# A change to a kernel

A Trainium2 kernel in raw Bass. Each change is traced through the code before it is run; then its result is given, and at the end why.

## The inputs

From the reference program:

~~~python
D_MODEL = 2048
BATCH = 1
SEQ = 512
DEPTH = 1
GLA_HEADS = 4
GLA_KEY_WIDTH = D_MODEL // 2
GLA_VAL_WIDTH = D_MODEL
GLA_DK = GLA_KEY_WIDTH // GLA_HEADS
GLA_DV = GLA_VAL_WIDTH // GLA_HEADS
GLA_GATE_RANK = 16
GLA_GATE_NORMALIZER = 16.0
GLA_CHUNK = 64
CONV_CHANNELS = D_MODEL
CONV_KERNEL = 31
PEER_HEADS = 8
PEER_N_KEYS = 128
PEER_N_EXPERTS = PEER_N_KEYS * PEER_N_KEYS
PEER_DKEY = 256
PEER_HALF = PEER_DKEY // 2
PEER_TOPK = 16
PEER_TOKEN_BLOCK = 128
EPS = 1e-6
IN_SIZES = (GLA_KEY_WIDTH, GLA_KEY_WIDTH, GLA_VAL_WIDTH, GLA_VAL_WIDTH,
            GLA_GATE_RANK, GLA_GATE_RANK, 2 * CONV_CHANNELS, D_MODEL, D_MODEL)
IN_WIDTH = 2 * GLA_KEY_WIDTH + 2 * GLA_VAL_WIDTH + 2 * GLA_GATE_RANK + 2 * CONV_CHANNELS + 2 * D_MODEL
kernel_name = "hybrid_gla_conformer_peer_encoder"
_drawn_inputs = setup_inputs
def setup_inputs(seed: int = 0) -> dict:
    key = jax.random.key(seed)
    ks = jax.random.split(key, 24)
    L, D = DEPTH, D_MODEL
    def nrm(k, shape, scale):
        return jax.random.normal(k, shape, jnp.float32) * scale
    return {
        "x": nrm(ks[0], (BATCH, SEQ, D), 1.0),
        "norm1_g": 1.0 + nrm(ks[1], (L, D), 0.02),
        "w_in": nrm(ks[2], (L, D, IN_WIDTH), D ** -0.5),
        "gla_gk_fwd_w": nrm(ks[3], (L, GLA_GATE_RANK, GLA_KEY_WIDTH), GLA_GATE_RANK ** -0.5),
        "gla_gk_fwd_b": nrm(ks[4], (L, GLA_KEY_WIDTH), 0.1),
        "gla_gk_bwd_w": nrm(ks[5], (L, GLA_GATE_RANK, GLA_KEY_WIDTH), GLA_GATE_RANK ** -0.5),
        "gla_gk_bwd_b": nrm(ks[6], (L, GLA_KEY_WIDTH), 0.1),
        "gla_onorm_g": 1.0 + nrm(ks[7], (L, GLA_HEADS, GLA_DV), 0.02),
        "gla_w_o": nrm(ks[8], (L, GLA_VAL_WIDTH, D), GLA_VAL_WIDTH ** -0.5),
        "conv_w": nrm(ks[9], (L, CONV_KERNEL, CONV_CHANNELS), CONV_KERNEL ** -0.5),
        "conv_b": nrm(ks[10], (L, CONV_CHANNELS), 0.01),
        "conv_ln_g": 1.0 + nrm(ks[11], (L, CONV_CHANNELS), 0.02),
        "conv_ln_b": nrm(ks[12], (L, CONV_CHANNELS), 0.01),
        "conv_w_pw2": nrm(ks[13], (L, CONV_CHANNELS, D), CONV_CHANNELS ** -0.5),
        "w_out": nrm(ks[14], (L, D, D), D ** -0.5),
        "norm2_g": 1.0 + nrm(ks[15], (L, D), 0.02),
        "peer_w_q": nrm(ks[16], (L, D, PEER_HEADS * PEER_DKEY), D ** -0.5),
        "peer_keys": nrm(ks[17], (L, PEER_HEADS, 2, PEER_N_KEYS, PEER_HALF), PEER_HALF ** -0.5),
        "peer_u": nrm(ks[18], (L, PEER_N_EXPERTS, D), D ** -0.5),
        "peer_v": nrm(ks[19], (L, PEER_N_EXPERTS, D), PEER_HEADS ** -0.5),
        "final_norm_g": 1.0 + nrm(ks[20], (D,), 0.02),
    }
def setup_inputs(seed=0):
    import zlib
    import numpy as np
    out = dict(_drawn_inputs(seed))
    spreads = {}
    factors = {'gla_gk_fwd_b': 3.084,
     'gla_gk_bwd_b': 3.06,
     'gla_onorm_g': 46.358,
     'conv_b': 4.042,
     'conv_ln_g': 40.974,
     'conv_ln_b': 80.518,
     'final_norm_g': 23.715,
     'norm2_g': 15.858}
    for name, (base, spread) in spreads.items():
        noise = np.random.default_rng([zlib.crc32(name.encode()), seed]).standard_normal(out[name].shape)
        drawn = base * np.exp(spread * noise) if base else spread * noise
        out[name] = __import__('jax').numpy.asarray(drawn.astype(out[name].dtype))
    for name, factor in factors.items():
        out[name] = (out[name] * factor).astype(out[name].dtype)
    return out
~~~

## The kernel

This version passes the check below. Parts that the changes do not touch are left out, as marked.

~~~python
import concourse.bass as bass
from concourse import mybir
from contextlib import ExitStack
import numpy as np
P = 128
F32 = mybir.dt.float32
U32 = mybir.dt.uint32
I32 = mybir.dt.int32
ALU = mybir.AluOpType
ACT = mybir.ActivationFunctionType
AX = mybir.AxisListType
D = 2048
T = 512
KT = D // P
# ... lines 15 to 23 left out
PH = 8
NK = 128
TOP = 16
# ... lines 27 to 34 left out
T1 = T - P
# ... lines 36 to 39 left out
TN = T1 - PAD
# ... lines 41 to 52 left out
SB_MA1 = SB_OG1 + 32
SB_MA1_LAST = SB_MA1 + 36
SB_GB1 = SB_MA1_LAST + 8
SB_PW1 = SB_GB1 + 16
SB_OUT1 = SB_PW1 + 16
SB_WQ1 = SB_OUT1 + 16
SB_MA2 = SB_WQ1 + 2 * PH
SB_MB2 = SB_MA2 + 32
SB_OUT2 = SB_MB2 + 32
SB_WQ2 = SB_OUT2 + 16
# ... lines 63 to 71 stand in the diff
GB_AT = 79
XC_AT, SQUARE_AT = 84, 85
RSTD_AT, ROOT_AT, RECIP_AT = 89, 89, 90
SCALE1_AT, SILU1_AT = 91, 91
PW_AT = 95
SCALE2_AT, SILU2_AT = 96, 97
RES1_AT = (103, 105, 107, 109)
# ... lines 79 to 91 stand in the diff
GATE_OUT_AT = 12
SCORES_AT = 13
SUMS_AT, ROOTS_AT, SCALE_AT = 9, 12, 14
QUERY_FROM, QUERY_STEP = 4, 4
class Chain:
    def __init__(self, eng, sem):
        self.eng, self.sem, self.n = eng, sem, 0
    def enter(self):
        self.start = self.n
    def leave(self):
        self.wait()
        self.eng.sem_inc(self.sem, self.start - self.n)
# ... lines 104 to 112 left out
def hold(eng, sem, value, passed):
    eng.wait_ge(sem, value)
    eng.sem_inc(passed, 1)
def hybrid_block(nc, x, x_t, col_rows, w_in, w_v, w_ga, w_gb, w_gk, gk_f_w, gk_b_w, onorm_g, w_o, w_oq, w_pw2, w_pwq, w_out, norm2_g, w_q,
# ... lines 117 to 120 left out
    with ctx:
        def sb(name, shape, dt=F32):
            return ctx.enter_context(nc.sbuf_tensor(name, shape, dt))
        def sem(name):
            return ctx.enter_context(nc.semaphore(name))
        def view(t, off, *shape):
            n = 1
            for s in shape:
                n *= s
            a = t[:, off:off + n]
            if len(shape) == 2:
                a = a.rearrange("p (a b) -> p a b", b=shape[1])
            elif len(shape) == 3:
                a = a.rearrange("p (a b c) -> p a b c", b=shape[1], c=shape[2])
            return a
        arena_h = sb("arena_h", [P, KT * T])
# ... lines 137 to 154 stand in the diff
        x2 = view(arena_o, 0, KT, T)
        cv = view(arena_c, 0, KT, T)
        h2 = view(arena_c, 0, KT, T)
        sq_x = view(arena_c, 0, KT, T)
        rstd_x = view(arena_c, SG, T)
        wgk = view(arena_c, SG + T, KT, 32 + RANK)
        o_ = [0]
        def take(*shape):
            n = 1
            for d in shape:
# ... lines 165 to 187 left out
        gbc_o = take(D)
        gkw = take(DK)
        glow = take(T)
        assert o_[0] <= SG, o_[0]
        sig0 = view(arena_c, RU, 2, 2, GL)
        upad0 = view(arena_c, RU + 600, 2, P + 2 * PAD)
        sigm0 = view(arena_c, RU + 1024, 2, 512)
        tmp0 = view(arena_c, RU + 4096, 512)
        mg0 = view(arena_c, RU + 6144, 4, 512)
        rstd0 = view(arena_c, RU + 1792, P)
        root0 = view(arena_c, RU + 1920, P)
        mgT0 = view(arena_c, RU + 2048, KT, P)
        sq0 = view(arena_c, RU + 4096, KT, P)
        junk0 = view(arena_c, RU + 6144, KT, P)
        s_0 = cv[:, :, P:2 * P].rearrange("p (c h) n -> p c h n", h=PH)
        u_keep = gate_all[:, 16:31, :].rearrange("p u k -> p (u k)").rearrange("p (t r) -> p t r", r=PAD)
        u_next = idx_all[:, 16:31, :].rearrange("p u k -> p (u k)").rearrange("p (t r) -> p t r", r=PAD).bitcast(F32)
        upad1 = view(arena_c, SG, 2, T1 + 2 * PAD)
        sig1 = view(arena_c, SG + 828, 2, T1)
        sigm1 = view(arena_c, SG + 1596, 2, P)
        sqr1 = view(arena_c, SG, 2, T1)
        rstd1 = view(arena_c, SG + 768, T1)
        tmp1 = view(arena_c, SG + 1200, 2, P)
        sgb1 = view(arena_c, MG, KT, P)
        mgT1 = hT[:, :, 0:P]
        qh1 = view(arena_c, SG + 1596, 2, P)
        s_1 = view(arena_c, MG, 2, PH, NK)
        sigm2 = view(arena_c, SG + 1200, 2, T2)
        mgT2 = hT[:, :, 0:T2]
        h2T2 = view(arena_h, 2 * D, KT, T2)
        gbc2_2 = view(arena_h, D, D)
        junk2 = view(arena_h, 0, KT, P)
# ... lines 220 to 230 stand in the diff
        def topk_work(at, n, **more):
            w, o = {}, at
            for name, shape, kind in (
                    ("vals", (2 * n, TOP), F32), ("s_rep0", (NK,), F32), ("s_rep1", (NK,), F32),
                    ("best", (n, TOP), F32),
                    ("pa", (n, TOP), F32), ("pb", (n, TOP), F32), ("ia", (n, TOP), F32), ("ib", (n, TOP), F32),
                    ("idxf", (2 * n, TOP), F32), ("ee", (n, TOP), F32), ("es", (n,), F32),
                    ("idx_u", (2 * n, TOP), U32), ("pos_u", (n, TOP), U32), ("pos_a", (n, TOP), U32),
                    ("pos_b", (n, TOP), U32)):
                w[name] = view(arena_c, o, *shape)
                if kind == U32:
                    w[name] = w[name].bitcast(U32)
# ... lines 243 to 246 left out
        work_00, end = topk_work(MG + 1280, 1, cand=view(arena_c, MG + 768, TOP * TOP),
                                 cand2=view(arena_c, MG + 1024, TOP * TOP),
                                 onehot=view(arena_c, MG + 1792, 1, TOP, TOP))
        assert end <= MG + 1792
        REST = PH - 1
        def spare(t, off, *shape):
            n = int(np.prod(shape))
            a = cv[:, 8 + t, 2 * P + off:2 * P + off + n]
            return a.rearrange("p (a b) -> p a b", b=shape[1]) if len(shape) == 2 else a
        half = REST * TOP
        work_0 = dict(vals=spare(0, 0, 2 * REST, TOP), s_rep=(spare(1, 0, NK), spare(1, NK, NK)),
# ... lines 258 to 260 left out
                      idx_u=spare(6, 0, 2 * REST, TOP).bitcast(U32), pos_u=spare(7, 0, REST, TOP).bitcast(U32),
                      pos_a=spare(7, half, REST, TOP).bitcast(U32),
                      pos_b=view(arena_c, MG + 256, REST, TOP).bitcast(U32),
                      cand=work_00["cand"], cand2=work_00["cand2"],
                      onehot=cv[:, 0:REST, 2 * P:4 * P].rearrange("p h (a b) -> p h a b", b=TOP))
        work_1, end = topk_work(SG, 1, cand=view(arena_c, SG + 600, TOP * TOP),
                                cand2=view(arena_c, SG + 856, TOP * TOP),
                                onehot=view(arena_c, SG + 856, 1, TOP, TOP))
        assert end <= SG + 600
        work_2, end = topk_work(SG, NB2, cand=view(arena_c, MG + 512, TOP * TOP),
                                cand2=view(arena_c, MG + 768, TOP * TOP),
# ... lines 272 to 285 stand in the diff
        act_g2 = view(arena_h, 2 * D + 544, 2, TOP)
        act_w2 = view(arena_h, 2 * D + 576, 2, TOP)
        gbc_f = view(arena_h, 3 * D, D)
        sq_f = view(arena_c, MG + 2048, KT, P)
        y_last = view(arena_h, 0, D)
        ps = [ctx.enter_context(nc.psum_tensor(f"bank{n}", [P, 512], F32)) for n in range(8)]
        const_step = sem("const_step")
        consts = sem("consts")
        x_in = [sem(f"x_in{b}") for b in range(NB)]
        cols_in = sem("cols_in")
# ... lines 296 to 347 left out
        ln0, ln1 = ({what: sem(f"ln{n}_{what}")
                     for what in ("sum", "xc", "sq", "ms", "root", "scaled", "act")}
                    for n in range(2))
        ln0["added"] = sem("ln0_added")
# ... lines 352 to 362 left out
        n2_h = sem("n2_h")
        n2_tr = sem("n2_tr")
        n2_ev = sem("n2_ev")
        keys_in = sem("keys_in")
        pq_mm = sem("pq_mm")
        pq_ev = sem("pq_ev")
        s_mm = sem("s_mm")
        s_ev = sem("s_ev")
        sm_in = sem("sm_in")
# ... lines 372 to 378 stand in the diff
        w_ready = sem("w_ready")
        diag1_ready = sem("diag1_ready")
        mix1_free = sem("mix1_free")
        idx2_ready = sem("idx2_ready")
        uv_ready = [sem(f"uv_ready{s}") for s in range(SLOTS)]
        dotted2 = sem("dotted2")
        uv_used = sem("uv_used")
        act2_done = sem("act2_done")
        diag_ready = sem("diag_ready")
# ... lines 388 to 407 left out
        def _(sp):
# ... lines 409 to 463 left out
            for half in range(2):
                part = slice(half * (D // 2), (half + 1) * (D // 2))
                sp.wait_ge(fin_y, NB + half)
                sp.dma_start(out_d[NB - 1][:, part], y_last[:, part]).then_inc(out_done, 16)
            sp.wait_ge(out_done, 16 * (NB + 1))
        @block.gpsimd
        def _(pool):
            G = nc.gpsimd
            G.memset(ident[:], 0.0).then_inc(const_step, 1)
# ... lines 473 to 479 stand in the diff
                            pattern=[[1, P]], channel_multiplier=-1).then_inc(consts, 1)
            G.memset(reset, 1.0).then_inc(const_step, 1)
            pool.wait_ge(const_step, 3)
            G.memset(reset.rearrange("p (c t) -> p c t", t=P)[:, :, 0:1], 0.0).then_inc(consts, 1)
            G.iota(iota_i[:], pattern=[[1, TOP]], base=0, channel_multiplier=0).then_inc(const_step, 1)
            pool.wait_ge(const_step, 4)
            G.tensor_copy(iota16[:], iota_i[:]).then_inc(consts, 1)
            for U in range(2 * PH):
                pool.wait_ge(idx_ready, U + 1)
# ... lines 489 to 500 stand in the diff
                with pool.Fori(0, PH // 2) as i:
                    for m in range(2):
                        hold(pool, idx_sem, i * 2 + (idx_first + m + 1), pool_passed)
                        for k in range(TOP):
                            n = m * TOP + k
                            at = bass.IndirectOffsetOnAxis(ap=idx[:, m, k:k + 1], axis=0)
                            hold(pool, uv_used, i * 2 * TOP + (first + n + 1), pool_passed)
                            s = n % SLOTS
                            pool.indirect_dma_start(out=uv_row[s], out_offset=None, in_=uv_tab, in_offset=at)\
                                .then_inc(uv_ready[s], 16)
            pair_gathers(idx_ready, idx_cur, 2 * PH, 0)
            pair_gathers(idx2_ready, idx_cur2, 0, PH * TOP)
        @block.scalar
        def _(act):
# ... lines 515 to 517 left out
            for c in range(4):
                act.wait_ge(x_in[c], 16)
                A(sq_x[:, 4 * c:4 * c + 2, :], hT[:, 4 * c:4 * c + 2, :], ACT.Square).then_inc(n1_sq, 1)
            act.wait_ge(n1_ms, 1)
            A(rstd_x, rstd_x, ACT.Sqrt).then_inc(n1_root, 1)
            act.dma_start(gbc_o, onorm_g.rearrange("a h e -> a (h e)").broadcast_to([P, D])).then_inc(gbc_in, 16)
# ... lines 524 to 580 left out
            act.dma_start(gbc2, norm2_g.broadcast_to([P, D])).then_inc(gbc_in, 16)
# ... lines 582 to 592 left out
            for g in range(4):
                act.wait_ge(ln0["xc"], g + 1)
                A(sq0[:, 4 * g:4 * g + 4, :], cv[:, 4 * g:4 * g + 4, 0:P], ACT.Square).then_inc(ln0["sq"], 1)
            group_gate0(0)
            act.wait_ge(ln0["ms"], 1)
            A(root0, rstd0, ACT.Sqrt).then_inc(ln0["root"], 1)
            def ln_out(ln, t, lo, hi):
                A(cv[:, t, lo:hi], cv[:, t, lo:hi], ACT.Silu, bias=cols[:, t, R_LB:R_LB + 1],
                  scale=cols[:, t, R_LG:R_LG + 1]).then_inc(ln["act"], 1)
            for t in range(KT):
                act.wait_ge(ln0["scaled"], t // 4 + 1)
                ln_out(ln0, t, 0, P)
# ... lines 605 to 641 left out
            def expert(U, k, dots=dotted, ahead=0):
                one = slice(k, k + 1)
                act.wait_ge(dots, U * TOP + (k + 1 + ahead))
                A(act_g[:, one], act_u[:, one], ACT.Gelu).then_inc(act_done, 1)
                act.wait_ge(act_done, U * TOP + (k + 1))
                A(act_w[:, one], act_g[:, one], ACT.Copy, scale=gate_all[:, bass.ds(U, 1), k]).then_inc(w_ready, 1)
            for h in range(PH):
# ... lines 649 to 652 left out
                for n, head in EARLY.items():
# ... lines 654 to 662 left out
            def first_taps(j):
                act.wait_ge(pair["glu1"]["use"], 2 * j + 4)
                for m in range(2):
                    t = 2 * j + m
                    A(cv[:, t, P:T], upad1[:, m, 0:T1], ACT.Identity, bias=cols[:, t, R_CB:R_CB + 1],
                      scale=cols[:, t, R_CW:R_CW + 1]).then_inc(tap1, 1)
            def og1_silu(j, s):
                for m in range(2):
                    act.wait_ge(og1["mm"], 4 * j + 2 * s + m + 1)
                    bank = ps[4 + 2 * s + m][:, 0:T1]
# ... lines 673 to 687 left out
            def beside(s):
                for j in range(8):
                    r = s - TURN_AT[j]
# ... lines 691 to 703 left out
                if 0 <= s - SQUARE_AT < 4:
                    for t in range(4 * (s - SQUARE_AT), 4 * (s - SQUARE_AT) + 4):
# ... lines 706 to 708 left out
                        A(sqr1[:, t % 2, :], cv[:, t, P:T], ACT.Square).then_inc(ln1["sq"], 1)
# ... lines 710 to 722 left out
                if s == PW_AT + 9:
                    act.wait_ge(pair["mb1"]["use"], 2 + 8)
                    act.dma_start(gbc2, norm2_g.broadcast_to([P, D])).then_inc(gbc_in, 16)
# ... lines 726 to 745 left out
                if s == NORM2_AT:
                    act.wait_ge(out2["free"], 4 + 8)
                    act.dma_start(gbc2_2, norm2_g.broadcast_to([P, D])).then_inc(gbc_in, 16)
                    norm2_sum(2, junk2)
                    act.wait_ge(n2_sum, 3)
                    norm2_sum(3, junk2)
                if s == NORM2_AT + 1:
                    norm2_root(2)
                    norm2_root(3)
                if NORM2_AT + 3 <= s < NORM2_AT + 5:
                    norm2_out(s - NORM2_AT - 1)
                if s == QUERY2_AT:
                    queries_out(2 * PH, 0, NB2, qh2)
                    scores_out(2 * PH, 0, NB2, lambda c: s_2[:, c])
                if s == STEPS - TOP + SCORES_AT:
# ... lines 761 to 773 stand in the diff
                for k in range(TOP):
                    expert(U, k, dotted2, -STEPS)
                    act.wait_ge(w_ready, U * TOP + (k + 1))
                    act.wait_ge(uv_used, U * TOP + (k + 1 - STEPS))
                    A(diag1[:, k % SLOTS, :], ident[:], ACT.Copy, scale=act_w[:, k:k + 1]).then_inc(diag1_ready, 1)
                    after(k)
            with act.Fori(2 * PH, 3 * PH - 2) as U:
                def head_beside(k):
                    if k == EXP_AT:
                        exponentials(U + 1, 1, work_2)
# ... lines 784 to 799 left out
            def two_units(i, after):
                for n in range(2 * TOP):
# ... lines 802 to 806 left out
                    A(act_w2[:, m, one], act_g2[:, m, one], ACT.Copy,
                      scale=gate_all[:, bass.ds(i * 2 + (SIDE + m), 1), k]).then_inc(act2_done, 1)
                    act.wait_ge(act2_done, i * 4 * TOP + (2 * n + 2))
                    act.wait_ge(uv_used, i * 2 * TOP + (PH * TOP + n + 1))
                    A(diag[:, n % SLOTS, :], ident[:], ACT.Copy, scale=act_w2[:, m, one]).then_inc(diag_ready, 1)
# ... lines 812 to 820 left out
            def gains_load():
                act.wait_ge(mix1_free, PH + 1)
                act.dma_start(gbc_f, final_g.rearrange("(a d) -> a d", a=1).broadcast_to([P, D])).then_inc(gbc_in, 16)
# ... lines 824 to 831 left out
        def _(dve):
            V = nc.vector
            chain = Chain(dve, dve_chain)
            def mean_square(dst, src, n):
                return V.tensor_scalar(small[:, dst:dst + 1], small[:, src:src + 1], 1.0 / n, EPS, ALU.mult, ALU.add)
            def inverse(dst, src):
                return V.reciprocal(small[:, dst:dst + 1], small[:, src:src + 1])
            for p in pair.values():
                dve.sem_inc(p["use"], 2)
            dve.sem_inc(og1["used"], 4)
# ... lines 842 to 848 stand in the diff
                dve.wait_ge(x_in[c], 16)
                chain.step(V.tensor_tensor(mine, hT[:, 4 * c + 2:4 * c + 4, :], hT[:, 4 * c + 2:4 * c + 4, :], ALU.mult))
                dve.wait_ge(n1_sq, c + 1)
                V.tensor_tensor(sq_x[:, 4 * c:4 * c + 2, :], sq_x[:, 4 * c:4 * c + 2, :], mine, ALU.add)\
                    .then_inc(n1_sum, 1)
            dve.wait_ge(n1_mm, 1)
            V.tensor_scalar(rstd_x, ps[0][:], EPS, None, ALU.add).then_inc(n1_ms, 1)
            dve.wait_ge(n1_root, 1)
            chain.step(V.reciprocal(rstd_x, rstd_x))
# ... lines 858 to 861 left out
            dve.wait_ge(consts, 5)
            dve.wait_ge(gbc_in, 16)
            with dve.Fori(0, HEADS) as h:
# ... lines 865 to 899 left out
                def merge_scores(c):
# ... lines 901 to 905 left out
                    V.copy_predicated(p_t[:, c % 2, :], causal.bitcast(U32), bank[:, 0:P]).then_inc(sc_done, 1)
# ... lines 907 to 934 left out
            with dve.Fori(0, KT // 4) as i:
                chain.enter()
                for m in range(2):
# ... lines 938 to 944 left out
                    for r in range(TAPS):
                        for t in range(2):
                            tile = i * 4 + (2 * m + t)
                            dst = cv[:, bass.ds(tile, 1), 0:P].rearrange("p a t -> p (a t)")
# ... lines 949 to 966 left out
            def add_tiles(first):
                chain.step(V.tensor_tensor(sq0[:, 0:8, :], first[:, 0:8], first[:, 8:16], ALU.add))
                chain.step(V.tensor_tensor(sq0[:, 0:4, :], sq0[:, 0:4, :], sq0[:, 4:8, :], ALU.add))
                chain.step(V.tensor_tensor(sq0[:, 0:2, :], sq0[:, 0:2, :], sq0[:, 2:4, :], ALU.add))
                V.tensor_tensor(sq0[:, 0, :], sq0[:, 0, :], sq0[:, 1, :], ALU.add).then_inc(ln0["added"], 1)
# ... lines 972 to 981 left out
            add_tiles(cv[:, :, 0:P])
            for n in range(8):
                og0_scale(n)
            dve.wait_ge(ln0["sum"], 1)
            for g in range(4):
                dst = cv[:, 4 * g:4 * g + 4, 0:P]
                V.tensor_tensor(dst, dst, ps[0][:, 0:P].unsqueeze(1).broadcast_to([P, 4, P]), ALU.subtract)\
                    .then_inc(ln0["xc"], 1)
            dve.wait_ge(ln0["sq"], 4)
            add_tiles(sq0)
            merge0(0)
            dve.wait_ge(ln0["sum"], 2)
            V.tensor_scalar(rstd0, ps[1][:, 0:P], EPS, None, ALU.add).then_inc(ln0["ms"], 1)
            dve.wait_ge(ln0["root"], 1)
            V.reciprocal(rstd0, root0).then_inc(ln0["ms"], 1)
            dve.wait_ge(ln0["ms"], 2)
            for g in range(4):
                dst = cv[:, 4 * g:4 * g + 4, 0:P]
                V.tensor_tensor(dst, dst, rstd0.unsqueeze(1).broadcast_to([P, 4, P]), ALU.mult)\
                    .then_inc(ln0["scaled"], 1)
# ... lines 1002 to 1009 left out
            def norm2_mean(b):
                dve.wait_ge(n2_sum, b + 1)
                mean_square(36 + b, 32 + b, D).then_inc(n2_ms, 1)
            def norm2(b, gain):
                dve.wait_ge(n2_root, b + 1)
                chain.step(inverse(44 + b, 40 + b))
                V.scalar_tensor_tensor(block_of(h2, b), block_of(x2, b), small[:, 44 + b:45 + b],
                                       gain, ALU.mult, ALU.mult).then_inc(n2_h, 1)
# ... lines 1018 to 1036 left out
            def topk_parts(first, count, nb, scores, w, place_in):
# ... lines 1038 to 1072 left out
                def softmax():
# ... lines 1074 to 1076 left out
                    chain.step(V.tensor_tensor(place_in(gate_all), ee,
# ... lines 1078 to 1098 left out
                    if k == GATE_OUT_AT:
                        softmax()
                return after
            def dot(n):
                there, value = landed(n)
                dve.wait_ge(there, value)
                row = by_tile(slot_of(n)[:, 0:D])
                V.scalar_tensor_tensor(row, row, 1.0, block_of(h2, n // P), ALU.mult, ALU.mult,
                                       accum_out=act_u[:, n % TOP:n % TOP + 1]).then_inc(dotted, 1)
# ... lines 1108 to 1114 stand in the diff
                p = pair["glu1"]
                if j:
                    dve.wait_ge(cv1_done, 2 * j)
                chain.mark(V.tensor_copy(upad1[:, :, 0:PAD], u_keep[:, 2 * j:2 * j + 2, :]))
                chain.step(V.tensor_copy(upad1[:, :, PAD:2 * PAD], u_next[:, 2 * j:2 * j + 2, :]))
                for m in range(2):
                    dve.wait_ge(p["val"], 2 * j + m + 1)
                    dve.wait_ge(p["sig"], 2 * j + m + 1)
                    V.tensor_tensor(upad1[:, m, 2 * PAD:PAD + T1], ps[2 + m][:, 0:TN], sig1[:, m, 0:TN], ALU.mult)\
                        .then_inc(p["use"], 1)
                dve.wait_ge(p["use"], 2 * j + 4)
            def conv1(j, first, end):
                for n in range(first, end):
                    r, m = n // 2, n % 2
                    dst = cv[:, 2 * j + m, P:T]
# ... lines 1130 to 1134 left out
                    ins = V.scalar_tensor_tensor(dst, upad1[:, m, r:r + T1], tap, dst, ALU.mult, ALU.add)
# ... lines 1136 to 1140 left out
            def og1_scale(j, s):
                for m in range(2):
                    t = 4 * j + 2 * s + m
                    dve.wait_ge(og1["sig"], t + 1)
                    V.tensor_tensor(oT[:, t, P:T], ps[4 + 2 * s + m][:, 0:T1], oT[:, t, P:T], ALU.mult)\
# ... lines 1146 to 1175 left out
            def beside(s):
                for j in range(8):
                    r, steps = s - TURN_AT[j], TURN_AT[j + 1] - TURN_AT[j]
# ... lines 1179 to 1184 left out
                if 0 <= s - XC_AT < 4:
                    dve.wait_ge(ln1["sum"], 1)
                    dve.wait_ge(cv1_done, KT)
                    mean = ps[0][:, 0:T1].unsqueeze(1).broadcast_to([P, 2, T1])
                    for g in range(2 * (s - XC_AT), 2 * (s - XC_AT) + 2):
                        dst = cv[:, 2 * g:2 * g + 2, P:T]
                        V.tensor_tensor(dst, dst, mean, ALU.subtract).then_inc(ln1["xc"], 1)
                if s == RSTD_AT:
                    dve.wait_ge(ln1["sq_used"], KT)
                    V.tensor_scalar(rstd1, ps[1][:, 0:T1], EPS, None, ALU.add).then_inc(ln1["ms"], 1)
# ... lines 1195 to 1197 left out
                if 0 <= s - SCALE1_AT < 2:
                    dve.wait_ge(ln1["ms"], 2)
                    for g in range(2 * (s - SCALE1_AT), 2 * (s - SCALE1_AT) + 2):
                        dst = cv[:, 4 * g:4 * g + 4, P:2 * P]
                        V.tensor_tensor(dst, dst, rstd1[:, 0:P].unsqueeze(1).broadcast_to([P, 4, P]), ALU.mult)\
                            .then_inc(ln1["scaled"], 1)
                if 0 <= s - SCALE2_AT < 4:
                    for g in range(2 * (s - SCALE2_AT), 2 * (s - SCALE2_AT) + 2):
                        dst = cv[:, 2 * g:2 * g + 2, 2 * P:T]
                        V.tensor_tensor(dst, dst, rstd1[:, P:T1].unsqueeze(1).broadcast_to([P, 2, T2]), ALU.mult)\
# ... lines 1208 to 1239 left out
            def indices(U):
                V.tensor_copy(idx_cur[:, U % 2, :], idx_all[:, U, :]).then_inc(idx_ready, 1)
# ... lines 1242 to 1246 left out
            for h in range(1, PH):
                find[2 * h - 2]()
                find[2 * h - 1]()
                for n, head in EARLY.items():
# ... lines 1251 to 1256 left out
            chain.step(V.memset(upad1[:, :, PAD + T1:], 0.0))
            for U in range(2 * PH):
# ... lines 1259 to 1262 left out
                for k in range(TOP):
                    s = U * TOP + k
                    if s in EARLY:
                        continue
                    dot(s)
                    takes = s in TURN_AT[:8]
                    if takes:
                        glu1_take(TURN_AT.index(s))
# ... lines 1271 to 1276 left out
                    if s < SUMS_FROM and not takes:
# ... lines 1278 to 1283 left out
            def close(U, b=2):
                dve.wait_ge(uv_used, U * TOP + (TOP + SLOTS - STEPS))
                add_sums(b, 4, mix1_free)
                dve.wait_ge(mix1_free, U + (2 - 2 * PH))
            def unit(U, b, after, closes=2):
                for k in range(TOP):
                    s = k % SLOTS
                    dve.wait_ge(uv_ready[s], (U - 2 * PH) * (16 * TOP // SLOTS) + (HAD + 16 * (k // SLOTS + 1)))
                    row = by_tile(uv_row[s][:, 0:D])
                    V.scalar_tensor_tensor(row, row, 1.0, block_of(h2, b), ALU.mult, ALU.mult,
                                           accum_out=act_u[:, k:k + 1]).then_inc(dotted2, 1)
# ... lines 1295 to 1297 left out
                    if k == COPY_AT:
                        nxt = U + 1
                        V.tensor_copy(idx_cur[:, bass.ds(nxt % 2, 1), :], idx_all[:, bass.ds(nxt, 1), :])\
# ... lines 1301 to 1310 left out
            def final_means(blocks):
                for b in blocks:
                    dve.wait_ge(fin_sum, b + 1)
                    mean_square(52 + b, 48 + b, D).then_inc(fin_ms, 1)
# ... lines 1315 to 1320 left out
            def two_units(b, lu, after, first=False):
                for n in range(2 * TOP):
                    m, k = n // TOP, n % TOP
                    s = n % SLOTS
                    dve.wait_ge(uv_ready[s], (lu + PH) * (16 * TOP // SLOTS) + (HAD + 16 * (n // SLOTS + 1)))
                    row = by_tile(uv_row[s][:, 0:D])
                    V.scalar_tensor_tensor(row, row, 1.0, block_of(h2, b), ALU.mult, ALU.mult,
                                           accum_out=act_u2[:, m, k:k + 1]).then_inc(dotted2, 1)
                    if k == TOP // 2:
                        dve.wait_ge(uv_used, lu * TOP + (PH * TOP + m * TOP + SLOTS))
                        V.tensor_copy(idx_cur2[:, 1 - m:2 - m, :], idx_all[:, bass.ds(lu + (SIDE + m + 1), 1), :])\
                            .then_inc(idx2_ready, 1)
                    if n == LAST_CLOSE_AT:
                        if first:
                            close(SIDE - 1)
                        else:
                            dve.wait_ge(uv_used, lu * TOP + (PH * TOP + SLOTS))
                            add_sums(b, 4, mix_free)
                            dve.wait_ge(mix_free, lu + 2)
                    if n == TOP + LAST_CLOSE_AT:
                        dve.wait_ge(uv_used, lu * TOP + (PH * TOP + TOP + SLOTS))
# ... lines 1342 to 1356 left out
            dve.wait_ge(uv_used, 2 * PH * TOP + SLOTS)
# ... lines 1358 to 1361 left out
            for half in range(2):
                part = slice(half * (D // 2), (half + 1) * (D // 2))
# ... lines 1364 to 1368 left out
        def _(pe):
            M = nc.tensor.matmul
# ... lines 1371 to 1375 left out
                                                   src(4 * g + q), ident[:])
                    last.then_inc(done, 1)
            def tile_ready(n, i=None, per=0):
                if i is None:
                    pe.wait_ge(w_in_slot[n % RING], 16 * (n // RING + 1))
                else:
                    pe.wait_ge(w_in_slot[n % RING], i * (16 // RING * per) + 16 * (n // RING + 1))
            pe.sem_inc(w_used, RING - 1)
            pe.wait_ge(consts, 2)
# ... lines 1385 to 1391 stand in the diff
                pe.wait_ge(n1_done, k + 1)
                last = M(ps[6][0:32 + RANK, :], wgk[:, k, :], hT[:, k, :], start=k == 0, stop=k == KT - 1)
            last.then_inc(glow_mm, 1)
            def project(slot, act_in, bank, lo=0, hi=T, at=0):
                for k in range(KT):
                    last = M(ps[bank][:, at:at + hi - lo], w_tile(slot)[:, k, :], act_in[:, k, lo:hi],
                             start=k == 0, stop=k == KT - 1)
                    if k == 0:
                        last.then_inc(w_used, 1)
                return last
            def scores(h, c):
                if c >= 2:
                    pe.wait_ge(sc_done, h * 4 + (c - 1))
                for d in range(2):
                    for m in range(MT):
                        last = M(ps[4 + c % 2][:, d * P:d * P + P], km[:, d, m, c * P:c * P + P],
# ... lines 1408 to 1417 left out
            for h in range(HEADS):
# ... lines 1419 to 1427 left out
                for u in range(4):
                    rank = slice(32 * (u // 2), 32 * (u // 2) + RANK)
                    M(ps[4 + u][:], gkw[rank, (u % 2) * P:(u % 2) * P + P], glow[rank, :],
                      start=True, stop=True).then_inc(z_mm, 1)
                pe.wait_ge(q_ev, h * 4 + 4)
                for s in range(4):
                    tile_ready(4 + s, h, HEAD_TILES)
                    for k in range(QUART):
                        kk = s * QUART + k
                        for b in range(NB):
                            last = M(ps[b][:], hT[:, kk, b * P:b * P + P], w_quart(s)[:, k, :],
# ... lines 1439 to 1453 left out
                for j, c in enumerate((3, 2, 1)):
                    if j == 2:
                        pe.wait_ge(ub_done, h * 6 + 2)
                    for m in range(MT):
                        M(ps[2 * (j % 2) + m][:], kmT[:, c, 1, m * P:m * P + P], v_tok[:, c, :],
                          start=True, stop=True).then_inc(ub_mm, 1)
                pe.wait_ge(ub_done, h * 6 + 6)
                for c in range(NB):
                    if c < NB - 1:
# ... lines 1463 to 1465 left out
                        for m in range(MT):
                            M(ps[m][:], kmT[:, c, 0, m * P:m * P + P], v_tok[:, c, :],
# ... lines 1468 to 1479 left out
                    for n, (lhs, rhs) in enumerate(terms):
                        last = M(ps[6 + c % 2][:], lhs, rhs, start=n == 0, stop=n == len(terms) - 1)
# ... lines 1482 to 1493 left out
                with pe.Fori(0, KT // 4) as i:
                    for m in range(2):
                        pe.wait_ge(p["use"], i * 2 + (base + m + 1))
                        two_tiles(first + 4 * m, i, 8, hT, 4 + 2 * m, lo, hi).then_inc(p["gate"], 1)
                        two_tiles(first + 4 * m + 2, i, 8, val_in, 5 + 2 * m, lo, hi).then_inc(p["val"], 1)
            pairs("glu0", SB_GLU0, hT, 0, GL)
            for n in range(8):
                if n == 4:
                    pe.wait_ge(pair["glu0"]["use"], 2 + 8)
# ... lines 1503 to 1509 stand in the diff
                    for k in range(QUART):
                        kk = s * QUART + k
                        last = M(ps[bank][:], tokens[:, kk, 0:P], w_quart(s)[:, k, :],
                                 start=kk == 0, stop=kk == KT - 1)
                        if k == 0:
                            last.then_inc(w_used, 1)
                return last
            def groups0(first, val_in, base):
                p = pair["m0"]
                for n in range(4):
                    m = n % 2
                    pe.wait_ge(p["use"], base + n + 1)
                    columns(first + 8 * n, None, 0, hT, 4 + 2 * m).then_inc(p["gate"], 1)
# ... lines 1523 to 1529 stand in the diff
            groups0(SB_MB0, cv, 4)
            def merged_turn(g):
                pe.wait_ge(mg0_done, g + 1)
                for q in range(4):
                    last = nc.tensor.transpose(ps[2 + g][:, q * P:q * P + P], mg0[:, g, q * P:q * P + P], ident[:])
                last.then_inc(mg0_tr, 1)
            for g in range(4):
                merged_turn(g)
            def project_out(i, first, lhs, nb, bank0, out, ready=None):
                for g in range(2):
                    for s in range(4):
# ... lines 1541 to 1543 left out
                        for k in range(QUART):
                            kk = s * QUART + k
                            for b in range(nb):
                                if kk == 0:
                                    pe.wait_ge(out["free"], i * (2 * nb) + (g * nb + b + 1))
                                last = M(ps[bank0 + g * nb + b][:], lhs(kk, b), w_quart(s)[:, k, :],
# ... lines 1550 to 1556 left out
            def norm2_turn(b):
                pe.wait_ge(n2_h, b + 1)
# ... lines 1559 to 1562 left out
            def head_scores(hg, m, nb, qh):
                for c in range(2):
                    pe.wait_ge(pq_ev, hg * 2 + (c + 1))
                    key = keysT[:, bass.ds((hg % PH) * 2 + c, 1), :].rearrange("p a n -> p (a n)")
                    for b in range(nb):
                        last = M(ps[4 * m + 2 + c][:, b * NK:b * NK + NK], qh[:, c, b * P:b * P + P], key,
# ... lines 1569 to 1608 left out
            for a in range(2):
                ma1(SB_MA1_LAST + 4 * a, 0, 8, a, 6 + a + 1)
            def mb1_gate(n):
                if n >= 4:
                    pe.wait_ge(pair["mb1"]["sig"], n - 3)
                two_tiles(SB_GB1 + 2 * n, None, 0, hT, 4 + n % 4, P, 2 * P).then_inc(pair["mb1"]["gate"], 1)
            pe.wait_ge(pair["ma1"]["use"], 2 + 8)
            for n in range(4):
                mb1_gate(n)
# ... lines 1618 to 1629 stand in the diff
            with pe.Fori(0, KT // 4) as i:
                for m in range(2):
                    pe.wait_ge(pair["mb1"]["use"], i * 2 + (m + 1))
                    two_tiles(SB_PW1 + 2 * m, i, 4, cv, 2 + m, P, 2 * P).then_inc(pair["mb1"]["val"], 1)
            pe.wait_ge(mg1_done, 8)
            pe.wait_ge(pair["mb1"]["sig"], 8)
            with pe.Fori(0, 2) as i:
                project_out(i, SB_OUT1, lambda kk, b: mgT1[:, kk, :], 1, 4, out1)
            norm2_turn(1)
            pe.wait_ge(n2_ev, 8)
# ... lines 1640 to 1643 left out
            pairs("m2", SB_MA2, oT, 2 * P, T)
            pe.wait_ge(pair["m2"]["use"], 2 + 8)
            pe.wait_ge(ln1["act"], 2 * KT)
            pairs("m2", SB_MB2, cv, 2 * P, T, 8)
            pe.wait_ge(pair["m2"]["use"], 2 + 16)
            with pe.Fori(0, 2) as i:
                project_out(i, SB_OUT2, lambda kk, b: mgT2[:, kk, b * P:b * P + P], NB2, 0, out2)
            for b in range(2, NB):
                norm2_turn(b)
            pe.wait_ge(n2_ev, 16)
# ... lines 1654 to 1660 stand in the diff
                    last = M(ps[4 + q][:], diag1[:, s % SLOTS, :], slot_of(s)[:, D + q * 512:D + q * 512 + 512],
                             start=s == SUMS_FROM, stop=s == STEPS - 1)
                last.then_inc(uv_used if s >= STEPS - SLOTS else row_used, 1)
                if s == QUERY2_AT:
                    head_scores(2 * PH, 0, NB2, qh2)
                first = (s - QUERY2_AT - 1) * QUERY_STEP
                if 0 <= first < 2 * KT:
                    for step in range(first, first + QUERY_STEP):
                        c, kk = step // KT, step % KT
                        if kk == 0:
                            tile_ready(SB_WQ2 + 2 + c, 0, 4)
                        last = M(ps[c][:, 0:T2], w_tile(2 + c)[:, kk, :], h2T2[:, kk, :],
# ... lines 1673 to 1677 left out
                if s == STEPS - TOP + SCORES_AT:
                    head_scores(2 * PH + 1, 0, NB2, qh2)
            def products(i, heads):
                for m in range(2):
                    for k in range(TOP):
# ... lines 1683 to 1685 left out
                        pe.wait_ge(diag1_ready, i * 2 * TOP + (STEPS - SUMS_FROM + n + 1))
                        for q in range(4):
                            last = M(ps[4 + q][:], diag1[:, k % SLOTS, :], uv_row[k % SLOTS][:, D + q * 512:D + q * 512 + 512],
# ... lines 1689 to 1693 left out
                        if 0 <= first < 2 * KT:
                            for step in range(first, first + QUERY_STEP):
# ... lines 1696 to 1698 left out
                                last = M(ps[c][:, 0:T2], w_tile(2 * m + c)[:, kk, :], h2T2[:, kk, :],
# ... lines 1700 to 1709 left out
            with pe.Fori(0, (UNITS - SIDE) // 2) as i:
                for n in range(2 * TOP):
                    m, k = n // TOP, n % TOP
                    s = n % SLOTS
# ... lines 1714 to 1718 left out
                    for q in range(4):
                        last = M(ps[4 * m + q][:], diag[:, s, :], uv_row[s][:, D + q * 512:D + q * 512 + 512],
# ... lines 1721 to 1730 left out
def laid_out(inputs):
# ... lines 1732 to 1735 left out
    ga = OGK + 2 * RANK + 2 * D
    out["w_ga"] = in_quarters(w_in[:, ga:ga + D])
    out["w_gb"] = in_quarters(w_in[:, ga + D:])
# ... lines 1739 to 1745 left out
    rows = np.concatenate([inputs["norm1_g"], inputs["conv_b"], inputs["conv_ln_g"], inputs["conv_ln_b"],
                           inputs["conv_w"][0], decay_b], axis=0)
    out["col_rows"] = rows.reshape(ROWS, KT, P).transpose(2, 1, 0)
    for name in ("gla_w_o", "conv_w_pw2", "peer_w_q"):
        out[name] = in_tiles(inputs[name][0])
    out["w_out"] = in_quarters(inputs["w_out"][0])
    out["peer_uv"] = np.concatenate([inputs["peer_u"][0], inputs["peer_v"][0]], axis=1)
    return out
def kernel(**inputs):
    import numpy as np
# ... lines 1756 to 1762 stand in the diff
        a = np.ascontiguousarray(inputs[name])
        arrays["in_" + name] = a
        args.append(nc.dram_tensor("in_" + name, a.shape, mb.dt.from_np(a.dtype), kind="ExternalInput").ap())
    out = nc.dram_tensor("out_0", (1, T, D), mb.dt.float32, kind="ExternalOutput").ap()
    hybrid_block(nc, *args, out)
    r = run_bass_kernel_spmd(nc, [arrays], core_ids=[0])
    return r.results[0]["out_0"]
~~~

## The check

Each version is built for the chip and then run in the instruction-level simulator with its race detector on. The run must end, and the outputs must be finite and agree with the reference within bounds. A version can fail by a data race, a semaphore race, a deadlock, NaN or inf, wrong values, a read of memory that it has not written, or a refusal by the build. The simulator fills memory that was never written with NaN and refuses most reads of bytes that still belong to an earlier tile.

## Change 1, to the kernel above

~~~diff
--- before.py
+++ after.py
@@ -63,9 +63,8 @@
 UNITS = NB * PH
 SIDE = 3 * PH
 STEPS = 2 * PH * TOP
-FIRST_SLOTS = 3
 SLOTS = 4
-TURN_AT = (3, 14, 25, 36, 46, 55, 64, 73, 81)
+TURN_AT = (4, 14, 25, 36, 46, 55, 64, 73, 81)
 OG_AT = (4, 7)
 IT_AT = (2, 5)
 X1_AT = 80
@@ -79,13 +78,13 @@
 NORM1_AT = 110
 QUERY1_AT = 115
 FIND_AT = 5
-EARLY = {0: 3, 1: 4, 2: 5}
+EARLY = {0: 3, 1: 4, 2: 5, 3: 6}
 M2_AT, M2_EVERY = P + 4, 5
 X2_AT = P + 46
 RES2_AT = (P + 85, P + 89, P + 93, P + 97)
 NORM2_AT = P + 98
 QUERY2_AT = P + 109
-FOUR_FROM, SUMS_FROM = P + 104, P + 106
+SUMS_FROM = P + 106
 COPY_AT = 11
 CLOSE_AT, LAST_CLOSE_AT = 0, 1
 EXP_AT = 11
@@ -137,18 +136,18 @@
         arena_o = sb("arena_o", [P, KT * T])
         YB = KT * T
         YB = KT * T
-        RU, MG = YB, YB + 2 * FIRST_SLOTS * D
+        RU, MG = YB, YB + 2 * SLOTS * D
         SG = MG + 4096
-        arena_c = sb("arena_c", [P, SG + 2080])
+        arena_c = sb("arena_c", [P, SG + 1932])
         wring = sb("wring", [P, RING * TILE])
         ident = sb("ident", [P, P])
-        ones_d = sb("ones_d", [P, P])
         iota_i = sb("iota_i", [P, TOP], I32)
         iota16 = sb("iota16", [P, TOP])
         cols = sb("cols", [P, KT, ROWS])
         small = sb("small", [P, 64])
         idx_all = sb("idx_all", [P, UNITS + 1, TOP], U32)
         gate_all = sb("gate_all", [P, UNITS, TOP])
+        ones_d = gate_all[:, PH:2 * PH, :].rearrange("p u k -> p (u k)")
         hT = view(arena_h, 0, KT, T)
         h2T = view(arena_h, 0, KT, T)
         oT = view(arena_o, 0, KT, T)
@@ -220,11 +219,11 @@
         qh2 = view(arena_c, SG + 1200, 2, T2)
         junk_h = hT[:, :, 0:P]
         s_2 = view(arena_c, MG, 2, NB2, NK)
-        first_row = [view(arena_c, RU + s * 2 * D, 2 * D) for s in range(FIRST_SLOTS)]
-        act_u = view(arena_c, SG + 2000, TOP)
-        act_g = view(arena_c, SG + 2016, TOP)
-        act_w = view(arena_c, SG + 2032, TOP)
-        idx_cur = view(arena_c, SG + 2048, 2, TOP).bitcast(U32)
+        uv_row = [view(arena_c, RU + s * 2 * D, 2 * D) for s in range(SLOTS)]
+        act_u = view(arena_c, SG + 1852, TOP)
+        act_g = view(arena_c, SG + 1868, TOP)
+        act_w = view(arena_c, SG + 1884, TOP)
+        idx_cur = view(arena_c, SG + 1900, 2, TOP).bitcast(U32)
         gbc2 = view(arena_c, MG, D)
         keysT = view(arena_c, MG + 2048, 2 * PH, NK)
         qh0 = view(arena_c, MG, 2, P)
@@ -272,14 +271,11 @@
                                 onehot=view(arena_c, MG + 1024, NB2, TOP, TOP))
         assert end <= SG + 1200
         diag1 = cols[:].rearrange("p k r -> p (k r)")[:, 0:SLOTS * P].rearrange("p (s f) -> p s f", f=P)
-        uv_row = [view(arena_h, 0, 2 * D)] + [first_row[s % FIRST_SLOTS] for s in range(FOUR_FROM - 3, FOUR_FROM)]
-        HAD = 16 * (STEPS - FOUR_FROM) // SLOTS
+        HAD = 16 * STEPS // SLOTS
         def slot_of(n):
-            return first_row[n % FIRST_SLOTS] if n < FOUR_FROM else uv_row[(n - FOUR_FROM) % SLOTS]
+            return uv_row[n % SLOTS]
         def landed(n):
-            if n < FOUR_FROM:
-                return row_ready[n % FIRST_SLOTS], 16 * (n // FIRST_SLOTS + 1)
-            return uv_ready[(n - FOUR_FROM) % SLOTS], 16 * ((n - FOUR_FROM) // SLOTS + 1)
+            return uv_ready[n % SLOTS], 16 * (n // SLOTS + 1)
         idx_cur2 = view(arena_c, SG + 1760, 2, TOP).bitcast(U32)
         diag = view(arena_h, 2 * D, SLOTS, P)
         act_u2 = view(arena_h, 2 * D + 512, 2, TOP)
@@ -372,7 +368,6 @@
         sm_exp = sem("sm_exp")
         s_free = sem("s_free")
         idx_ready = sem("idx_ready")
-        row_ready = [sem(f"row_ready{s}") for s in range(FIRST_SLOTS)]
         dotted = sem("dotted")
         row_used = sem("row_used")
         act_done = sem("act_done")
@@ -473,7 +468,7 @@
             pool.wait_ge(const_step, 1)
             G.affine_select(out=ident[:], in_=ident[:], compare_op=ALU.not_equal, fill=1.0, base=0,
                             pattern=[[-1, P]], channel_multiplier=1).then_inc(consts, 1)
-            G.memset(ones_d[:], 1.0 / D).then_inc(consts, 1)
+            G.memset(ones_d, 1.0 / D).then_inc(consts, 1)
             G.memset(causal, 1.0).then_inc(const_step, 1)
             pool.wait_ge(const_step, 2)
             G.affine_select(out=causal, in_=causal, compare_op=ALU.is_ge, fill=0.0, base=0,
@@ -489,12 +484,7 @@
                 for k in range(TOP):
                     n = U * TOP + k
                     at = bass.IndirectOffsetOnAxis(ap=idx_cur[:, U % 2, k:k + 1], axis=0)
-                    if n < FOUR_FROM:
-                        pool.wait_ge(row_used, n + 1)
-                    else:
-                        pool.wait_ge(row_used, n)
-                        if n == FOUR_FROM:
-                            pool.wait_ge(n2_h, 4)
+                    pool.wait_ge(row_used, n + 1)
                     pool.indirect_dma_start(out=slot_of(n), out_offset=None, in_=uv_tab, in_offset=at)\
                         .then_inc(landed(n)[0], 16)
             def pair_gathers(idx_sem, idx, idx_first, first):
@@ -761,13 +751,13 @@
                     queries_out(2 * PH + 1, 0, NB2, qh2)
                     act.wait_ge(s_free, 2 * PH + 1)
                     scores_out(2 * PH + 1, 0, NB2, lambda c: s_2[:, c])
-            for s in range(len(EARLY) - 1, STEPS):
+            for s in range(2, STEPS):
                 if s >= len(EARLY):
                     expert(s // TOP, s % TOP)
                 if s >= SUMS_FROM:
                     k = s % TOP
                     act.wait_ge(w_ready, s + 1)
-                    act.wait_ge(row_used, s)
+                    act.wait_ge(row_used, s + 1)
                     A(diag1[:, s % SLOTS, :], ident[:], ACT.Copy, scale=act_w[:, k:k + 1]).then_inc(diag1_ready, 1)
                 beside(s)
             def unit_on_diag(U, after):
@@ -842,7 +832,7 @@
             for o in (out0, out1):
                 dve.sem_inc(o["free"], 2)
             dve.sem_inc(out2["free"], 4)
-            dve.sem_inc(row_used, FIRST_SLOTS)
+            dve.sem_inc(row_used, SLOTS)
             dve.sem_inc(mix_free, 2)
             for c in range(4):
                 mine = sq_x[:, 4 * c + 2:4 * c + 4, :]
@@ -1108,7 +1098,7 @@
             def add_row(n):
                 b, k = n // P, n % TOP
                 dve.wait_ge(w_ready, n + 1)
-                dve.wait_ge(row_used, n + FIRST_SLOTS)
+                dve.wait_ge(row_used, n + SLOTS)
                 V.scalar_tensor_tensor(block_of(x2, b), by_tile(slot_of(n)[:, D:2 * D]),
                                        act_w[:, k:k + 1], block_of(x2, b), ALU.mult, ALU.add).then_inc(row_used, 1)
             def glu1_take(j):
@@ -1385,7 +1375,7 @@
             for c in range(4):
                 pe.wait_ge(n1_sum, c + 1)
                 for m in range(2):
-                    last = M(ps[0][:], ones_d[:], sq_x[:, 4 * c + m, :], start=c + m == 0, stop=c == 3 and m == 1)
+                    last = M(ps[0][:], ones_d, sq_x[:, 4 * c + m, :], start=c + m == 0, stop=c == 3 and m == 1)
             last.then_inc(n1_mm, 1)
             pe.wait_ge(wgk_in, 16)
             for k in range(KT):
@@ -1503,7 +1493,7 @@
                 two_tiles(SB_OG0 + 2 * n, None, 0, hT, n, 0, P).then_inc(og0["mm"], 1)
             pe.wait_ge(og0["used"], 1)
             pe.wait_ge(ln0["added"], 1)
-            M(ps[0][:, 0:P], ones_d[:], sq0[:, 0, :], start=True, stop=True).then_inc(ln0["sum"], 1)
+            M(ps[0][:, 0:P], ones_d, sq0[:, 0, :], start=True, stop=True).then_inc(ln0["sum"], 1)
             def columns(first, i, per, tokens, bank):
                 for s in range(4):
                     tile_ready(first + s, i, per)
@@ -1523,7 +1513,7 @@
                     columns(first + 8 * n + 4, None, 0, val_in, 5 + 2 * m).then_inc(p["val"], 1)
                     if base + n == 0:
                         pe.wait_ge(ln0["added"], 2)
-                        M(ps[1][:, 0:P], ones_d[:], sq0[:, 0, :], start=True, stop=True).then_inc(ln0["sum"], 1)
+                        M(ps[1][:, 0:P], ones_d, sq0[:, 0, :], start=True, stop=True).then_inc(ln0["sum"], 1)
             pe.wait_ge(og0["used"], 8)
             groups0(SB_MA0, oT, 0)
             pe.wait_ge(ln0["act"], KT)
@@ -1618,12 +1608,12 @@
             pe.wait_ge(pair["glu1"]["use"], 2 + KT)
             pe.wait_ge(cv1_done, KT)
             for t in range(KT):
-                last = M(ps[0][:, 0:T1], ones_d[:], cv[:, t, P:T], start=t == 0, stop=t == KT - 1)
+                last = M(ps[0][:, 0:T1], ones_d, cv[:, t, P:T], start=t == 0, stop=t == KT - 1)
             last.then_inc(ln1["sum"], 1)
             for n in range(4):
                 for t in range(4 * n, 4 * n + 4):
                     pe.wait_ge(ln1["sq"], t + 1)
-                    M(ps[1][:, 0:T1], ones_d[:], sqr1[:, t % 2, :], start=t == 0, stop=t == KT - 1)\
+                    M(ps[1][:, 0:T1], ones_d, sqr1[:, t % 2, :], start=t == 0, stop=t == KT - 1)\
                         .then_inc(ln1["sq_used"], 1)
                 mb1_gate(4 + n)
             pe.wait_ge(ln1["act"], KT)
@@ -1654,7 +1644,7 @@
             for c in range(2):
                 tile_ready(SB_WQ2 + c, 0, 4)
                 project(SB_WQ2 + c, h2T2, c, 0, T2).then_inc(pq_mm, 1)
-            pe.wait_ge(row_used, SUMS_FROM + FIRST_SLOTS)
+            pe.wait_ge(row_used, SUMS_FROM + SLOTS)
             for s in range(SUMS_FROM, STEPS):
                 pe.wait_ge(diag1_ready, s - SUMS_FROM + 1)
                 for q in range(4):
@@ -1756,7 +1746,7 @@
     import concourse.bacc as bacc
     from concourse import mybir as mb
     from concourse.bass_utils import run_bass_kernel_spmd
-    nc = bacc.Bacc("TRN2", target_bir_lowering=False, num_devices=1)
+    nc = bacc.Bacc("TRN2", target_bir_lowering=False, num_devices=1, dynamic_dma_scratch_size=1024)
     arrays, args = {}, []
     inputs = laid_out({name: np.asarray(a) for name, a in inputs.items()})
     for name in _INS:
~~~

### Trace

1. The hunks, in order.
 - Constants: `FIRST_SLOTS` and `FOUR_FROM` go; `TURN_AT[0]` goes from 3 to 4; `EARLY` gains `3: 6`.
 - `RU, MG` now allow four row slots. `arena_c` ends at `SG + 1932`. `ones_d` becomes units 8 to 15 of `gate_all`.
 - `uv_row` lies wholly at `RU`; `act_u`, `act_g`, `act_w` and `idx_cur` move to `SG + 1852..1932`.
 - `HAD`, `slot_of` and `landed` use one ring of four; the `row_ready` semaphores go.
 - Pool: the memset operand, and one wait for every gather, without `n2_h`.
 - ACT: the loop starts at the literal 2, and the `row_used` wait is `s + 1`.
 - DVE: `row_used` is seeded with 4, and `add_row` waits for `n + SLOTS`.
 - PE: `ones_d` operands, and a wait for `SUMS_FROM + SLOTS`.
 - Builder: `dynamic_dma_scratch_size=1024`.

2. Does it fit? Old offsets in fp32 elements: RU=8192, MG=8192+12288=20480, SG=24576, end 26656. New: MG=24576, SG=28672, end 30604, so `arena_c` is 122416 bytes against 106624.
 `arena_h` and `arena_o` are 32768 bytes each. `RING` and `TILE` are defined in left-out lines; a tile is KT*P=2048 elements, and four quarters per group suggest RING=4, hence 32768 bytes. The printed `rows` concatenation gives 1+3+31+1=36 rows, so `cols` is 2304. The rest is ident 512, the two iotas 128, small 256, idx_all 33*64=2112 and gate_all 2048.
 New total: 122416+65536+32768+2304+512+128+256+2112+2048=228080. Old total: 106624 in place of 122416, plus 512 for `ones_d`, which is 212800.
 The Trainium skill (SBUF) gives 224 KiB less a 16 KiB descriptor carveout, about 208 KiB, and the old total just fits. With a 1024-byte carveout the limit is about 228,200, leaving about 100 bytes. It fits, given that RING.

3. Can SWDGE work in a 1024-byte carveout? The Trainium skill (DMA) has 16-byte descriptors in rings on 16-partition groups, so 1024 bytes hold 64 per partition. A 128-row gather takes about 8 data descriptors plus one per engine on each side. `row_used` and `uv_used` keep at most four gathers in flight, about 36. That is below 64 if a 16 KiB row stays one descriptor. The Trainium skill does not say whether it is split, nor how the builder treats the size. This stays a residual risk.

4. New overlaps in `arena_c`? The takes end at or below the old SG, since the passing version asserted it, and 24576 is exactly the new MG. So MG and SG views overlap the takes less than before. Slot 3 is RU+12288..16384. Early RU views reach at most RU+8192 (`mg0`, `junk0`). Slot 3 touches only old take space; its first writer is gather 3, behind `idx_ready`, incremented by DVE after the top-k of block 0's head 0 and so far behind the GLA phase.

5. The SG tail: `upad1` is 2*(384+30)=828, `sig1` 828..1596, `sigm1` and `qh1` 1596..1852. `act_u` is 1852..1868, `act_g` ..1884, `act_w` ..1900, `idx_cur` 1900..1932. `wgk` ends at SG+512+768=1280 and `sigm2` at 1712; `idx_cur2` at 1760..1792 is unchanged. These touch at 1852 without overlap.

6. Is `ones_d` intact at each read? `G.memset(ones_d, 1.0 / D).then_inc(consts, 1)` writes it, and PE waits for `consts` 2. The operand is 8*16=128 contiguous fp32 per partition, [P,128], legal as stationary operand. `u_keep` takes units 16..30, so it is disjoint. Block 0's gates are units 0..7.
 The last PE readers are the `sqr1` matmuls, each incrementing `ln1["sq_used"]`. Could the softmax of unit 8 overwrite it first? DVE executes `dve.wait_ge(ln1["sq_used"], KT)` at step 89. Unit 8 needs block 1's queries, at `QUERY1_AT = 115`, after norm2 of block 1, itself built on ln1's output. DVE, the gate writer, has therefore passed the 16 increments. The alias closes on that wait. The body of `place_in` is partly left out, but its units follow the query blocks.

7. Gather counts. The seed is 4. Gather 0 needs 1 and gather 3 needs 4: all four are free at once. Gather 4 needs 5, row 0 released. Gather 234 needs 235=4+231, rows 0..230, and slot 234%4=2 last held row 230. Gather 255 needs 256=4+252, rows 0..251. PE increments `row_used` for s<252, so the count is reached; rows 252..255 give `uv_used` 1..4.
 Pair gather 0 is row 256, slot 0, and waits for `uv_used` 1, which is row 252, also slot 0. The rings join exactly.

8. Landing counts. `landed(0)` is slot 0 at 16; `landed(255)` is slot 3 at 1024. `HAD` = 16*256/4 = 1024. Unit 16, k=0 waits for 1024+16. One outstanding gather per slot semaphore is kept, because refill follows release and release follows the landed wait. So the in-flight sharing warned of in the DMA page does not arise. Final values reach 2048 per slot; the Trainium skill does not say that this is too large.

9. Release waits. `add_row(0)` needs 4, the seed; `add_row(233)` needs 237=4+233. PE waits for 234+4=238, all DVE additions done, before its first increment: one writer at a time. ACT for s=234 waits for 235, met by row 230. For s=238 it waits for 239=4+235, so row 234 has been consumed and `diag1` slot 2 is free. At s=255 the value is 256, reachable. The old wait named the same row.

10. The early row. DVE skips s in `EARLY`, so a turn at 3 would lose `glu1_take(0)`; the first turn is now 4, which is not skipped. ACT from s=2: steps 2 and 3 run only `beside`; expert starts at 4. With j=0, r is -2, -1, 0 at steps 2, 3, 4, so earlier turn work is not dropped. Row 3 is dotted at head 6, inside `range(1, PH)`. Gather 3 needs only the seed and `idx_ready`.

11. Who adds early rows? DVE's early body (1251-1256) and the additions at 1271-1283 are left out. The old gather 3 needed row 0 added before `dot(3)`, so an early addition existed there. Step 3 both had a take and followed the early rows; step 4 now stands in that place. Nothing printed shows a skipped or doubled `add_row`.

12. Is the lost `pool.wait_ge(n2_h, 4)` needed? It protected `h2T`/`gbc2_2`/`junk2` space in `arena_h` from slot 0 at elements 0..4096. No row lands there now. `y_last` at 0..2048 has `junk2` as predecessor, whose sums DVE waited for through `n2_sum`, and `gbc2_2` starts at D. `diag` at 2D is untouched.

13. Weighing: no certain fault is found. The riskiest new access is `ones_d` inside `gate_all`, closed by `dve.wait_ge(ln1["sq_used"], KT)`. Next come the small descriptor scratch and the about 100 bytes left, then the unseen early additions. The forecast is that the version passes.

Verdict before the run: it passes the check (chance of passing: 80 in 100).

### Result

The version passed the check. It also gave the right result on a Trainium2 chip.

## Why change 1 passed

A near version deadlocked:

~~~text
DeadlockException: Deadlock detected!
simulate(): machine quiescent with 17 timeline(s) still parked — deadlock:
  core 0 I-1266: parked on SemWait { wait: SyncWait { sync_type: semaphore, id: 228, ant_name: Some("row_used"), wait_mode: sem_ge_imm, wait_value: Some(9), wait_reg: None }, receive_overhead_ns: 8 }
  core 0 I-14134: parked on SemWait { wait: SyncWait { sync_type: semaphore, id: 164, ant_name: Some("glu1_use"), wait_mode: sem_ge_reg, wait_value: None, wait_reg: Some("PE_tmp_14130") }, receive_overhead_ns: 12 }
[cut]
~~~

From that version to this one:

~~~diff
--- before.py
+++ after.py
@@ -65,5 +65,5 @@
 STEPS = 2 * PH * TOP
 SLOTS = 4
-TURN_AT = (3, 14, 25, 36, 46, 55, 64, 73, 81)
+TURN_AT = (4, 14, 25, 36, 46, 55, 64, 73, 81)
 OG_AT = (4, 7)
 IT_AT = (2, 5)
~~~

The first convolution turn could most easily have broken. `EARLY` now holds row 3, and the DVE loop runs `if s in EARLY: continue` before `takes = s in TURN_AT[:8]` and `glu1_take(TURN_AT.index(s))`. A turn at step 3 is therefore never taken. `TURN_AT = (4, ...)` puts it at the first step that is not skipped.

The near version kept 3. `glu1_take(0)`, whose two products increment `p["use"]`, never ran. `glu1_use` was short by two, so PE parked on it, through `PE_tmp_14130`. ACT's `first_taps(0)` needs `use` at 4, of which the seed gives 2, so it likely stopped there; the cut message does not show it.

The wait for `row_used` 9 is likely gather 8: seed 4 plus rows 0 to 4. Row 4 is the first that is not early, and its addition never came.

The deciding rule is in the code: a skipped step must not carry a turn. In the kernel before the change, `EARLY` ended at 2 and turn 3 was safe. The passing version deadlocks nowhere, and the chip gave the right result.

The trace in hindsight. The forecast was right. Step 10 decided it: it says that a turn at 3 "would lose `glu1_take(0)`", and the near run shows that. Step 13 ranked the `ones_d` alias as riskiest, but its closing wait holds.

228080 bytes leave about 100 of about 228,200, and the last `landed` value and `HAD` are both 1024.

Step 2 guessed `RING`, step 3 the builder's scratch handling, and steps 6, 10 and 11 leaned on left-out bodies. The pass settles the fit in the build and the early additions. The chip result settles, for this input, that the small scratch sufficed.

To carry over. When more iterations are peeled out of a loop that skips them with `continue`, check that no other work scheduled by step number, such as an entry of `TURN_AT`, falls on a newly skipped step.
